# A change to a kernel

A Trainium2 kernel in raw Bass. Each change is traced through the code before it is run; then its result is given, and at the end why.

## The inputs

From the reference program:

~~~python
D_MODEL = 1024
BATCH = 1
SEQ = 256
DEPTH = 2
DEC_BATCH = 1
DEC_SEQ = 1024
PAST_LEN = 512
GRID_W = 64
DN_DK = 128
DN_DV = 128
DN_HEADS = (D_MODEL // 2) // DN_DV
DN_WIDTH = DN_HEADS * DN_DV
DN_CHUNK = 64
CONV_W = 3
SC_GROUPS = 4
SC_WIDTH = D_MODEL // 4
FO_GROUPS = 4
FO_GROUP_W = (D_MODEL // 4) // FO_GROUPS
FO_WIDTH = FO_GROUPS * FO_GROUP_W
D_MIX = DN_WIDTH + SC_WIDTH + FO_WIDTH
IN_SPLITS = (3 * DN_WIDTH, DN_WIDTH, DN_HEADS, DN_HEADS, DN_HEADS, DN_HEADS,
             SC_WIDTH, SC_WIDTH, SC_WIDTH, FO_WIDTH)
D_IN = sum(IN_SPLITS)
N_EXPERTS = 16
EC_CAPACITY = 2
D_EXPERT = 1024
N_MOD = 6
RMS_EPS = 1e-6
POS_BASE = 10000.0
kernel_name = 'hybrid_deltanet_conv_fourier_ec_diffusion_step'
_drawn_inputs = setup_inputs
def setup_inputs(seed: int = 0) -> dict:
    key = jax.random.key(seed)
    ks = jax.random.split(key, 24)
    f32 = jnp.float32
    nrm = lambda k, shape, s: jax.random.normal(k, shape, f32) * s
    dt = jnp.exp(jax.random.uniform(ks[11], (DEPTH, 2, DN_HEADS), f32,
                                    minval=math.log(1e-3), maxval=math.log(1e-1)))
    return {
        'x_prompt': nrm(ks[0], (BATCH, SEQ, D_MODEL), 1.0),
        'x_sample': nrm(ks[1], (DEC_BATCH, DEC_SEQ, D_MODEL), 1.0),
        'state_delta': nrm(ks[2], (DEC_BATCH, DEPTH, 2, DN_HEADS, DN_DK, DN_DV), DN_DK ** -0.5),
        'c': nrm(ks[3], (DEC_BATCH, D_MODEL), 1.0),
        'c_ctx': nrm(ks[4], (D_MODEL,), 1.0),
        'w_ada': nrm(ks[5], (DEPTH, D_MODEL, N_MOD * D_MODEL), 0.5 * D_MODEL ** -0.5),
        'b_ada': nrm(ks[6], (DEPTH, N_MOD * D_MODEL), 0.02),
        'norm1_w': 1.0 + nrm(ks[7], (DEPTH, D_MODEL), 0.02),
        'norm2_w': 1.0 + nrm(ks[8], (DEPTH, D_MODEL), 0.02),
        'w_in': nrm(ks[9], (DEPTH, D_MODEL, D_IN), D_MODEL ** -0.5),
        'dn_conv_w': nrm(ks[10], (DEPTH, CONV_W, 3 * DN_WIDTH), CONV_W ** -0.5),
        'dn_a_log': jnp.log(jax.random.uniform(ks[12], (DEPTH, 2, DN_HEADS), f32, minval=1.0, maxval=16.0)),
        'dn_dt_bias': jnp.log(jnp.expm1(dt)),
        'dn_norm_w': 1.0 + nrm(ks[13], (DEPTH, DN_DV), 0.02),
        'sc_conv_w': nrm(ks[14], (DEPTH, CONV_W, SC_WIDTH), CONV_W ** -0.5),
        'w_out': nrm(ks[15], (DEPTH, D_MIX, D_MODEL), D_MIX ** -0.5),
        'w_router': nrm(ks[16], (DEPTH, D_MODEL, N_EXPERTS), D_MODEL ** -0.5),
        'w_gate': nrm(ks[17], (DEPTH, N_EXPERTS, D_MODEL, D_EXPERT), D_MODEL ** -0.5),
        'w_up': nrm(ks[18], (DEPTH, N_EXPERTS, D_MODEL, D_EXPERT), D_MODEL ** -0.5),
        'w_down': nrm(ks[19], (DEPTH, N_EXPERTS, D_EXPERT, D_MODEL), D_EXPERT ** -0.5),
        'final_norm_w': 1.0 + nrm(ks[20], (D_MODEL,), 0.02),
    }
def setup_inputs(seed=0):
    import zlib
    import numpy as np
    out = dict(_drawn_inputs(seed))
    spreads = {}
    factors = {'state_delta': 5.7, 'norm2_w': 6.567, 'dn_norm_w': 8.0, 'final_norm_w': 2.945}
    for name, (base, spread) in spreads.items():
        noise = np.random.default_rng([zlib.crc32(name.encode()), seed]).standard_normal(out[name].shape)
        drawn = base * np.exp(spread * noise) if base else spread * noise
        out[name] = jnp.asarray(drawn.astype(out[name].dtype))
    for name, factor in factors.items():
        out[name] = (out[name] * factor).astype(out[name].dtype)
    return out
~~~

## The kernel

This version passes the check below. Parts that the changes do not touch are left out, as marked.

~~~python
from contextlib import ExitStack
import concourse.bass as bass
from concourse import mybir
F32 = mybir.dt.float32
BF16 = mybir.dt.bfloat16
U32 = mybir.dt.uint32
I32 = mybir.dt.int32
ALU = mybir.AluOpType
ACT = mybir.ActivationFunctionType
AX = mybir.AxisListType
ds = bass.ds
P = 128
D = 1024
KT = D // P
DEPTH = 2
LAT, CTX = 1024, 256
LT, CT = LAT // P, CTX // P
T = LT + CT
N = T * P
# ... lines 20 to 23 left out
EXPERTS = 16
CAPL, CAPC = 2 * LAT // EXPERTS, 2 * CTX // EXPERTS
CAP = CAPL + CAPC
LEVELS = [1, 2, 4, 8, 16, 32, 64]
EPS = 1e-6
BANK = 512
R_ADA, R_N1, R_N2, R_DNC, R_SCC, R_DNN = 0, 48, 56, 64, 100, 106
ROWS = 107
SH1, SC1, G1, SH2, SC2, G2 = 0, 8, 16, 24, 32, 40
Q_G, Q_NB, Q_B, Q_GC, Q_EG, Q_KEND, Q_END, Q_GL = range(8)
# ... lines 34 to 45 stand in the diff
        def sem(name):
            return ctx.enter_context(nc.semaphore(name))
        ring = sb("ring", [P, 6 * 4096])
        hT = ring[:, 0:KT * N].rearrange("p (k n) -> p k n", k=KT)
        yT = ring[:, KT * N:2 * KT * N]
        hw = ring[:, 2 * KT * N:].rearrange("p (j k c) -> p j k c", j=4, k=KT)
        area = sb("area", [P, 19200])
# ... lines 53 to 56 left out
        def pair(at):
            return area[:, at:at + 2560].rearrange("p (d c n) -> p d c n", d=2, n=P)
# ... lines 59 to 65 stand in the diff
            view = pair_of[:, 0, a:b, :]
            return bass.AP(view.tensor, view.offset, [view.ap[0], (2 * s, (b - a) * P // (2 * s)), (N + s, 2), (1, s)])
        def blocks(ap, s):
            return ap.rearrange("p c n -> p (c n)").rearrange("p (a h n) -> p a h n", h=2, n=s)
        spare = [area[:, at:at + N] for at in range(6400, 16640, N)]
        oo = area[:, 8960:10240].rearrange("p (c n) -> p c n", n=P)
        chain = sb("chain", [P, 4, 4, P])
        cst = sb("cst", [P, NCONST])
        ident, ones, triF, triB, strictF, strictB = (cst[:, P * i:P * i + P] for i in range(6))
# ... lines 75 to 78 left out
        eps_col = cst[:, P * 17:P * 17 + 1]
        qscale_col = cst[:, P * 17 + 1:P * 17 + 2]
        middle_col = cst[:, P * 17 + 2:P * 17 + 3]
        LM = sb("LM", [P, T, P])
# ... lines 83 to 88 left out
        A1 = sb("A1", [P, KT, 2])
        A2 = sb("A2", [P, KT, 2])
# ... lines 91 to 99 stand in the diff
        def ada_buffers(region):
            cut = region.rearrange("p (i k c) -> p i k c", i=5, k=KT)
            return [cut[:, 0], cut[:, 1]], cut[:, 2], cut[:, 3:5].rearrange("p i k c -> p (i k) c")
        ada_w = yT[:, 4 * N:4 * N + 4096].rearrange("p (k c) -> p k c", k=KT)
        ada_rows = yT[:, 4 * N + 4096:8 * N].rearrange("p (g c) -> p g c", g=2)
# ... lines 105 to 107 left out
                                               for i in range(4))
        hs = sb("hs", [P, 8, 2, T])
# ... lines 110 to 116 stand in the diff
        curi = sb("curi", [P, 2, 2], U32)
        xt = [area[:, 1024 * i:1024 * i + 1024] for i in range(2)]
# ... lines 119 to 146 left out
        QUARTERS, QW = P // CAPC, D // (P // CAPC)
# ... lines 148 to 153 left out
        ps = ctx.enter_context(nc.psum_tensor("ps", [P, 8 * BANK], F32))
        PAB = [ps[:, 0:N], ps[:, 4 * BANK:4 * BANK + N]]
        GATE_TILES = [b // P for a, b in SPANS]
        GATE_ROWS = ps[:, 7 * BANK:8 * BANK]
        FILL = [ps[:, 3 * BANK:4 * BANK], ps[:, 7 * BANK:8 * BANK]]
# ... lines 159 to 163 left out
        def chunks(ap):
            return ap.rearrange("p (c n) -> p c n", n=P)
        def spread(col, n):
            return col.unsqueeze(len(col.shape)).to_broadcast(list(col.shape) + [n])
        def over(mat, n):
            return mat.unsqueeze(1).to_broadcast([P, n, P])
        local = []
        def lsem(name):
            s = sem(name)
            local.append(s)
            return s
        stored = lsem("stored")
        dve_step, pool_step = lsem("dve_step"), lsem("pool_step")
        shared = [lsem(f"phase_count{i}") for i in range(28)]
        (consts_in, pos_in, cond_ps, cond_ready, ada0_ps, row_pos_ps, pos_added, vectors_ps,
         vectors_ready, mod_rows_ready, mod_cols_ps) = shared[0:11]
        ada0_in, cond_zero = shared[11:15], shared[15]
        (gate_weights_in, xn_ready, x_squares, xnT_ps, hT_dve, hT_act, inv_ms, inv_rms, gate_rows_ps, gate_rows_sb) = (
# ... lines 182 to 189 stand in the diff
         h2_act, x2_squares, x2_inv_ms, x2_inv_rms, logits_exp, logits_max, mix_added, lists_ready,
         first_token_set, diag2_ready, g2_ps, logit_rows_ps, logit_rows_sb) = shared[0:20] + shared[22:24]
        x2_in = shared[20:22]
        (norm_w_in, y_squares, y_inv_ms, y_inv_rms, y_ready) = shared[0:5]
        hs_ready, hcw_ready, conv0 = (lsem(x) for x in (
            "hs_ready", "hcw_ready", "conv0"))
        ada_in = [lsem("ada_in0"), lsem("ada_in1")]
        ada_rows_sb, ada_rows_ps, ada_ps = lsem("ada_rows_sb"), lsem("ada_rows_ps"), lsem("ada_ps")
        ks_ps, vprime, vnew_ps, vnew_sb, upd_ps, o_half, o_done = (lsem(x) for x in (
            "ks_ps", "vprime", "vnew_ps", "vnew_sb", "upd_ps", "o_half", "o_done"))
# ... lines 200 to 212 stand in the diff
        ring_landed = [sem(f"ring_landed{i}") for i in range(6)]
        ring_free = [sem(f"ring_free{i}") for i in range(6)]
        epoch = []
        for b in range(2):
            e = {n: sem(f"{n}{b}") for n in (
# ... lines 218 to 223 left out
        ep_arrive = [sem(f"ep_arrive{b}") for b in range(2)]
        ep_go = [{x: sem(f"ep_go_{x}{b}") for x in ("pe", "act", "dve")} for b in range(2)]
        scattered = [sem("scattered_lat"), sem("scattered_ctx")]
# ... lines 227 to 245 left out
        def aff_tile(t):
            j, at = (t, 0) if t < 4 else (t - 4, 32) if t < LT else (t - LT, 64)
# ... lines 248 to 264 left out
        def meet(eng, who):
            eng.drain().then_inc(arrive, 1)
            eng.wait_ge(go[who], 1)
            eng.sem_clear(go[who])
# ... lines 269 to 295 left out
        ys_t = y_sample[0].rearrange("(t p) d -> t p d", p=P)
# ... lines 297 to 303 stand in the diff
            def load_ring(slot, e):
# ... lines 305 to 309 left out
            def take(s):
                sp.wait_ge(s, 1)
                sp.sem_clear(s)
# ... lines 313 to 348 left out
            for l in range(DEPTH):
# ... lines 350 to 359 left out
                if l == 0:
                    sp.wait_ge(cond_zero, 2)
                    first_weights()
                    for t in range(LT):
                        sp.wait_ge(pos_added, 2 * (t + 1))
                        sp.dma_start(xres_t[t], x0[t]).then_inc(x_kept, 16)
                    sp.dma_start(xres[LAT:N, :], x_prompt[0]).then_inc(x_kept, 16)
# ... lines 367 to 372 left out
                meet(sp, "sp")
                def head(h, following):
                    for s in range(2):
                        sp.dma_start(chain[:, s, 0], sd[ds(l * 8 + h + 4 * s, 1)].rearrange("a k v -> (a k) v")
# ... lines 377 to 382 stand in the diff
                    take(hw_free[0])
# ... lines 384 to 386 left out
                    sp.wait_ge(x_kept, 16 * (LT + 1))
                    sp.wait_ge(state_ready, 4 * CT)
# ... lines 389 to 465 left out
        def _(pe):
            mm = nc.tensor.matmul
            def transposes(dst, src, n=P):
                return nc.tensor.transpose(dst, src, ident[0:src.shape[0], 0:src.shape[0]])
# ... lines 470 to 498 left out
            def project(j, dst, part=range(KT)):
                for k in part:
                    for a, b in SPANS:
                        last = mm(dst[:, a:b], hw[:, j, k, :], hT[:, k, a:b], start=(k == 0), stop=(k == KT - 1))
                return last
            for l in range(DEPTH):
# ... lines 505 to 510 left out
                for t in range(T + 1):
                    if t < T:
                        pe.wait_ge(xn_ready, t + 1)
                        for k in range(KT):
                            if t >= 2 and t % 2 == 0 and k % 4 == 0:
                                pe.wait_ge((hT_act, hT_dve)[k // 4], 2 * t)
                            at = 2 * P * k + P * (t % 2)
# ... lines 518 to 534 left out
                    elif t > GATE_TILES[0]:
                        first_q(0, 2)
# ... lines 537 to 542 stand in the diff
                       start=True, stop=True)
                meet(pe, "pe")
                with nc.Fori(0, HEADS, engines=(mybir.EngineType.PE,), hint_back_edge=True) as h:
                    def ada_products(g):
                        pe.wait_ge(ada_in[g], 16)
                        for k in range(KT):
                            q = k % 4
# ... lines 550 to 575 stand in the diff
                        for _ in range(min(n, len(z_steps))):
                            k, half = z_steps.pop(0)
                            a, b = SPANS[half]
                            last = mm(FILL[half], hw[:, 3, k, :], hT[:, k, a:b], start=(k == 0), stop=(k == KT - 1))
# ... lines 580 to 598 stand in the diff
                                      start=True, stop=True)
                        last.then_inc(gram_ps, 1)
                    z_fill(4)
                    for g, (a, b) in enumerate(SETS):
                        pe.wait_ge(decayed, g + 1)
# ... lines 604 to 607 left out
                    pe.wait_ge(silu_done, 3)
                    for g, (a, b) in enumerate(SETS):
                        for cc in range(a, b):
                            last = transposes(chunks(BACK[g])[:, cc - a], chunks(v_silu)[:, cc])
                        last.then_inc(vtok_ps, 1)
# ... lines 613 to 675 left out
                    pe.wait_ge(fill_out, 3)
                    pe.wait_ge(qk_masked, 2)
# ... lines 678 to 684 stand in the diff
                                pe.wait_ge(state_ready, PREV[n] + 1)
                            elif x == 3:
# ... lines 687 to 695 left out
                        if step == 0:
                            pe.wait_ge(ada_rows_sb, 2)
                            pe.wait_ge(u_merged, 3 * len(LEVELS))
# ... lines 699 to 714 left out
                    for m in range(8):
                        last = transposes(chunks(FILL[m // 4])[:, m % 4], ada_rows[:, m // 4, P * (m % 4):P * (m % 4) + P])
                    last.then_inc(ada_ps, 1)
# ... lines 718 to 729 stand in the diff
                    for j in range(4):
                        n = 4 * t + j
# ... lines 732 to 778 left out
                for t in range(2):
# ... lines 780 to 788 left out
                    at = rest * BANK
# ... lines 790 to 799 left out
                def mix_part(i, half, ks):
                    at = (2 * (i % 2) + half) * BANK
# ... lines 802 to 869 left out
                def gather_T(b):
                    E = epoch[b]
# ... lines 872 to 885 left out
                with nc.Fori(0, EXPERTS // 2, engines=(mybir.EngineType.PE,), hint_back_edge=True) as i:
                    for b in range(2):
                        E = epoch[b]
                        pe.wait_ge(E["xe_sb"], 10)
                        for m in range(KT):
# ... lines 891 to 896 left out
                            for i in range(2):
                                at = (4 + m % 2) * BANK + CAP * i
# ... lines 899 to 911 left out
                        for half in range(2):
                            arrived(4 + half)
                            at = (6 + half) * BANK
# ... lines 915 to 918 left out
                        for k in range(KT):
                            for j in range(QUARTERS):
                                at = QW * (j % 2)
# ... lines 922 to 933 left out
        def _(act):
# ... lines 935 to 963 left out
            for l in range(DEPTH):
                for t in range(T + 1):
# ... lines 966 to 973 left out
                    if t >= 2 and t % 2 == 0:
                        u, s = t - 2, int(t - 2 >= LT)
                        act.wait_ge(xnT_ps, u + 2)
                        for k in range(4):
                            f(hT[:, k, P * u:P * u + 2 * P], ps[:, 2 * P * k:2 * P * k + 2 * P], ACT.Identity,
                              scale=A1[:, k, s:s + 1], bias=mod[:, SH1 + k, s:s + 1]).then_inc(hT_act, 1)
# ... lines 980 to 988 left out
                f(gs[:, Q_B], gate[:, 0:8], ACT.Exp, scale=-1.0).then_inc(gate_exp, 1)
                f(alog[:, 0, :], alog[:, 0, :], ACT.Exp).then_inc(gate_exp, 1)
                act.wait_ge(gate_abs, 1)
                f(gate_gc, gate_gc, ACT.Exp, scale=-1.0).then_inc(gate_log, 1)
                act.wait_ge(gate_abs, 2)
                f(gate_gl, gate_eg, ACT.Ln).then_inc(gate_log, 1)
                def squares(finished):
                    for n, cc in finished:
                        act.wait_ge(o_done, n + 1)
                        f(PP[:, cc], oo[:, cc], ACT.Square, accum_out=small[:, cc:cc + 1]).then_inc(o_sq, 1)
                with act.Fori(0, HEADS) as h:
                    def silu(j):
                        act.wait_ge(conv_done, j + 1)
                        dst = (kq[:, :, 1], kq[:, :, 0], chunks(v_silu))[j]
# ... lines 1003 to 1012 stand in the diff
                                act.wait_ge(gate_sums, 2)
# ... lines 1014 to 1024 stand in the diff
                                act.wait_ge(x_kept, 16 * (LT + 1))
                        f(spare[j], PAB[1 - j % 2], ACT.Copy, scale=hcw[:, 3 + j:4 + j]).then_inc(conv0, 1)
# ... lines 1027 to 1039 stand in the diff
                            last = f(vtok[:, cc], chunks(BACK[g])[:, cc - a], ACT.Copy, scale=key_norm[:, cc:cc + 1])
                        last.then_inc(vtok_ready, 1)
                    for i in range(6):
                        for g, (a, b) in enumerate(SETS):
                            act.wait_ge(prod_ps, 3 * i + g + 1)
                            f(PP[:, a:b], chunks(PROD[g])[:, 0:b - a], ACT.Copy).then_inc(prod_sb, 1)
                        for g, (a, b) in enumerate(SETS[0:3 if i < 5 else 0]):
                            act.wait_ge(back_ps, 3 * i + g + 1)
                            f(RS[:, a:b], chunks(BACK[g])[:, 0:b - a], ACT.Copy).then_inc(back_sb, 1)
                        if i == 0:
                            act.wait_ge(fill_ps, 1)
                            for half in range(2):
                                f(zT[:, 512 * half:512 * half + 512], FILL[half], ACT.Silu).then_inc(z_out, 1)
# ... lines 1053 to 1076 left out
                    f(small[:, 20:20 + T], small[:, 10:10 + T], ACT.Sqrt).then_inc(o_rms, 1)
                    meet(act, "act")
                for t in range(2):
# ... lines 1080 to 1085 stand in the diff
                    act.wait_ge(branch_ps, 4 * t + 3)
                    act.sem_inc(hw_free[1], 1)
                    f(spare[4 + t], PAB[0], ACT.Copy).then_inc(branch_act, 1)
                for n in range(4):
# ... lines 1090 to 1096 left out
                    else:
                        f(YF(t)[:, 0:HT], dst.rearrange("p (c n) -> p c n", n=256), ACT.Copy).then_inc(channel_dft_sb, 1)
# ... lines 1099 to 1109 left out
                for i in range(T):
# ... lines 1111 to 1127 left out
                    for k in range(KT if s else 4):
                        f(h2T[i % 2][:, k, :], ps[:, 4 * BANK + P * k:4 * BANK + P * k + P], ACT.Identity,
                          scale=A2[:, k, s:s + 1], bias=mod[:, SH2 + k, s:s + 1]).then_inc(h2_act, 1)
# ... lines 1131 to 1140 left out
                def modulate(b):
                    E = epoch[b]
                    act.wait_ge(E["xe_ps"], 1)
                    for k in range(4):
                        f(xeT[b][:, k, 0:CAPL], ps[:, P * k:P * k + P], ACT.Identity, scale=A2[:, k, 0:1],
                          bias=mod[:, SH2 + k, 0:1]).then_inc(E["xe_sb"], 1)
                modulate(0)
                with act.Fori(0, EXPERTS // 2):
                    for b in range(2):
                        E = epoch[b]
# ... lines 1151 to 1172 left out
        def _(dve):
# ... lines 1174 to 1209 left out
            for l in range(DEPTH):
# ... lines 1211 to 1259 left out
                with dve.Fori(0, HEADS) as h:
                    step.reset()
                    v.memset(chain[:, 2:4, 0], 0.0).then_inc(ctx_zero, 1)
                    v.tensor_copy(hs[:, 0:2].rearrange("p q d t -> p (q d) t"), gs[:, 0:2].rearrange(
                        "p q (d h) t -> p (q d) (h t)", d=2)[:, :, ds(h * T, T)]).then_inc(hs_ready, 1)
# ... lines 1265 to 1270 stand in the diff
                            ins = v.scalar_tensor_tensor(out=dst[:, lo + 1:hi], in0=src[:, lo:hi - 1],
                                                         scalar=hcw[:, j:j + 1], in1=dst[:, lo + 1:hi],
                                                         op0=ALU.mult, op1=ALU.add)
                        step(ins)
                        for lo, hi in SEGS:
                            ins = v.scalar_tensor_tensor(out=dst[:, lo:hi - 1], in0=src[:, lo + 1:hi],
                                                         scalar=hcw[:, 6 + j:7 + j], in1=dst[:, lo:hi - 1],
# ... lines 1278 to 1298 stand in the diff
                        v.tensor_tensor(MT[:, a:b], src[:, :, 0], LM[:, a:b], ALU.mult)
                        v.tensor_tensor(QK[:, 0, a:b], src[:, :, 1], DM[:, a:b], ALU.mult).then_inc(decayed, 1)
                    def merge_u(i, s, g, a, b):
# ... lines 1302 to 1304 left out
                        v.copy_predicated(both_ways(U, a, b, s), over(partner[i], b - a),
                                          blocks(chunks(PROD[g])[:, 0:b - a], s)).then_inc(u_merged, 1)
                    def merge_d(i, s, g, a, b):
# ... lines 1308 to 1310 left out
                        v.copy_predicated(both_ways(DD, a, b, s), over(partner[i], b - a),
                                          blocks(chunks(BACK[g])[:, 0:b - a], s)).then_inc(d_merged, 1)
# ... lines 1313 to 1340 left out
                    for stp, live in SCAN:
# ... lines 1342 to 1355 left out
                        for n, x, cc in live:
                            dve.wait_ge(upd_ps, n + 1)
                            v.scalar_tensor_tensor(out=chain[:, x, 0], in0=chain[:, x, 0],
                                                   scalar=hs[:, Q_GL, x % 2, cc:cc + 1], in1=XB(x)[:, P:2 * P],
                                                   op0=ALU.mult, op1=ALU.add).then_inc(state_ready, 1)
                            dve.wait_ge(o_half, n + 1)
# ... lines 1362 to 1368 stand in the diff
                    v.tensor_tensor(oo, oo, spread(small[:, 20:20 + T], P), ALU.mult).then_inc(o_normed, 1)
                    dve.wait_ge(ada_ps, 1)
                    for g in range(2):
                        step(v.tensor_reduce(ada_cols[:, 4 * g:4 * g + 4], FILL[g].rearrange(
# ... lines 1373 to 1516 left out
                def modulate(b):
                    E = epoch[b]
# ... lines 1519 to 1530 left out
                with dve.Fori(0, EXPERTS // 2) as i:
                    for b in range(2):
                        E = epoch[b]
                        for m in range(KT):
                            dve.wait_ge(E["gate_sb"], m + 1)
                            at = (4 + m % 2) * BANK + CAP
# ... lines 1537 to 1567 left out
        def _(pool):
            g = nc.gpsimd
            def ada_tile(buf, prod, sums, at, done, done0, chain_sem, n0):
# ... lines 1571 to 1576 left out
                for s in range(2):
# ... lines 1578 to 1580 left out
                    g.tensor_tensor(sums[:, at + s, :], prod[:, 0], prod[:, 1], ALU.add).then_inc(done, 1)
                    pool.wait_ge(done, done0 + s + 1)
                return n
            for l in range(DEPTH):
# ... lines 1585 to 1602 stand in the diff
                    g.tensor_tensor(QK[:, 1], QK[:, 0], over(triB, T), ALU.mult).then_inc(qk_masked, 1)
                    pool.wait_ge(qk_masked, 1)
                    g.tensor_tensor(QK[:, 0], QK[:, 0], over(triF, T), ALU.mult).then_inc(qk_masked, 1)
# ... lines 1606 to 1616 left out
                def gather(b, e):
                    E = epoch[b]
# ... lines 1619 to 1632 left out
                with pool.Fori(0, EXPERTS // 2) as i:
                    for b in range(2):
                        E, O = epoch[b], epoch[1 - b]
# ... lines 1636 to 1672 left out
def _constants():
# ... lines 1674 to 1676 left out
    parts = [row == col, np.ones((P, P)), row <= col, row >= col, row > col, row < col]
    beside = (row // 2 == col // 2) & (row != col)
    parts += [beside & (col % 2 == 0), beside & (col % 2 == 1), beside & ((col % 4 == 0) | (col % 4 == 3))]
    parts += [(row // (2 * s) == col // (2 * s)) & (row // s != col // s) for s in LEVELS[1:]]
    ang = 2 * np.pi * np.outer(i % 64, i % 64) / 64
# ... lines 1682 to 1687 stand in the diff
        ang = 2 * np.pi * (np.outer(np.arange(n), np.arange(n)) % n) / n
        return (np.stack([np.cos(ang), -np.sin(ang)]) / np.sqrt(n * 64)).astype(np.float32)
    quarter = D // 4
    omega = 10000.0 ** (-np.arange(quarter, dtype=np.float64) / quarter)
    def pos(n):
        a = np.arange(n)[:, None] * omega
        return np.concatenate([np.sin(a), np.cos(a)], axis=1).astype(np.float32)
# ... lines 1695 to 1715 left out
~~~

## The check

Each version is built for the chip and then run in the instruction-level simulator with its race detector on. The run must end, and the outputs must be finite and agree with the reference within bounds. A version can fail by a data race, a semaphore race, a deadlock, NaN or inf, wrong values, a read of memory that it has not written, or a refusal by the build. The simulator fills memory that was never written with NaN and refuses most reads of bytes that still belong to an earlier tile. The race detector takes semaphore waits and drains, with what follows from them, as order. Queue order serves between TensorE's matmuls and transposes, except in the row-tile case below; on another engine it does not order a compute instruction's write after an earlier compute instruction's read, whatever the distance. It also counts as data races, when nothing orders them, two engines on one PSUM bank and 32-partition quadrant, reads included; two matmuls from different row tiles of one tiling mode into one bank and quadrant; and two Pool instructions in which different Q7 cores both read or both write the same 16 partitions, the cores being counted from each operand's start partition. A wait on an engine's compute instruction covers its earlier compute instructions. Most reads of SBUF or PSUM bytes last written under another tensor's name are refused, padding included.

## Change 1, to the kernel above

~~~diff
--- before.py
+++ after.py
@@ -34,12 +34,13 @@
 SPANS = [(0, 512), (512, 1024), (1024, 1280)]
 GROUPS = [(0, 4), (4, 8), (8, 10)]
 SEGS = [(0, LAT), (LAT, N)]
-NCONST = 128 * (6 + 3 + len(LEVELS) - 1 + 2) + 3 + EXPERTS
+NCONST = 128 * (6 + 3 + len(LEVELS) - 1 + 2) + 3 + 48 + EXPERTS
 def trunk(nc, x_prompt, x_sample, state_delta, c, c_ctx, w_ada, b_ada, norm1_w, norm2_w, w_in, dn_conv_w,
           dn_a_log, dn_dt_bias, dn_norm_w, sc_conv_w, w_out, w_router, w_gate, w_up, w_down, final_norm_w,
           consts, dft_lat, dft_ctx, pos_row, pos_col, row_select, y_prompt, y_sample, new_state):
     xres = nc.dram_tensor("xres", (N, D), F32, kind="Internal").ap()
     xnorm = nc.dram_tensor("xnorm", (N, D), F32, kind="Internal").ap()
+    cumulated = nc.dram_tensor("cumulated", (2, T, P), F32, kind="Internal").ap()
     with ExitStack() as ctx:
         def sb(name, shape, dt=F32):
             return ctx.enter_context(nc.sbuf_tensor(name, shape, dt))
@@ -59,7 +60,7 @@
         U = area[:, 6400:8960].rearrange("p (d c n) -> p d c n", d=2, n=P)
         DD = area[:, 8960:11520].rearrange("p (d c n) -> p d c n", d=2, n=P)
         DM, MT, RS, PP = (area[:, at:at + N].rearrange("p (c n) -> p c n", n=P) for at in (11520, 12800, 14080, 15360))
-        LL, GT, QK = pair(11520), pair(16640), pair(16640)
+        GB, QK = pair(16640), pair(16640)
         D2, U2 = RS, PP
         v_silu = area[:, 2560:3840]
         def both_ways(pair_of, a, b, s):
@@ -91,9 +92,11 @@
         g1b = sb("g1b", [P, 2, D])
         crow = g1b[0:16, 0, 0:P]
         modrow = g1b[:].rearrange("p s d -> p (s d)")
+        cum_rows = g1b[0:32 + T, 1, 0:P]
         w48 = sb("w48", [P, KT, 48])
         w16, wr = w48[:, :, 0:32], w48[:, :, 16:48]
         quarter_sum = cst[:, NCONST - EXPERTS:NCONST]
+        query_rows, key_rows = (cst[:, at:at + 32] for at in (P * 17 + 3, P * 17 + 19))
         gate_rows = LM[:].rearrange("p c n -> p (c n)")
         logit_rows = area[:, 16256:16384]
         alog = sb("alog", [P, 2, 8])
@@ -110,7 +113,7 @@
         key_norm, key_scale = hs[:, Q_B, 0], hs[:, Q_B, 1]
         hcw = sb("hcw", [P, 16])
         small = sb("small", [P, 64])
-        key_log, query_floor = small[:, 40:40 + T], small[:, 50:50 + T]
+        key_square, query_floor = small[:, 40:52], small[:, 52:64]
         tw = sb("tw", [P, 2, 17])
         ix = sb("ix", [P, 2, 17], U32)
         cur = sb("cur", [P, 2, 2])
@@ -182,8 +185,8 @@
             shared[16:24] + shared[26:28])
         row_pos_sb, mod_ready = lsem("row_pos_sb"), lsem("mod_ready")
         (states_in, o_ms, o_rms, o_normed, oT_ps, conv_done, kv_ps, qk_squares, square_sums_ps, key_scaled,
-         vtok_ps, silu_done, key_log_ready, key_norms_ready, vtok_ready, state_ready, floor_ready, tri_gates,
-         betas_ready, exponent_ps, decay_ready, gram_ps, decayed, u_ready, d_ready, qk_masked) = shared[0:26]
+         vtok_ps, silu_done, key_square_ready, key_norm_ready, vtok_ready, state_ready, floor_ready, exponents_ready,
+         betas_ready, key_scale_ready, decay_ready, gram_ps, decayed, u_ready, d_ready, qk_masked) = shared[0:26]
         (tables_in, w_out_in, branch_ps, channel_dft_ps, position_dft_ps, g1_ps, branch_act,
          channel_dft_sb, middle_tap, g1_ready, sine_ready, branch_dve, diag_ready, halves_folded) = shared[0:14]
         (mix_ps, x2T_ps, logits_ps, aff_rows_ps, lists_ps, mix_gated, x2_normed, aff_ready, h2_dve,
@@ -200,13 +203,16 @@
         gate_exp, gate_abs, gate_log, gate_dve, gate_sum_ps, gate_sums, gate_exps, o_sq, fill_ps = (lsem(x) for x in (
             "gate_exp", "gate_abs", "gate_log", "gate_dve", "gate_sum_ps", "gate_sums", "gate_exps", "o_sq", "fill_ps"))
         fill_out, z_out, ctx_zero = lsem("fill_out"), lsem("z_out"), lsem("ctx_zero")
+        cum_rows_out, cum_rows_sb, cum_kept, cum_in = (lsem(x) for x in (
+            "cum_rows_out", "cum_rows_sb", "cum_kept", "cum_in"))
+        square_rows_ps, square_rows_sb = lsem("square_rows_ps"), lsem("square_rows_sb")
         mt_ps, lm_ready, u_ps, u_merged, d_merged, back_ps, back_sb, prod_ps, prod_sb = (lsem(x) for x in (
             "mt_ps", "lm_ready", "u_ps", "u_merged", "d_merged", "back_ps", "back_sb", "prod_ps", "prod_sb"))
         pairs_set, u2_ready, d2_ready = lsem("pairs_set"), lsem("u2_ready"), lsem("d2_ready")
         tile_in = [lsem(f"tile_in{t}") for t in range(T)]
         tile_out = [lsem(f"tile_out{i}") for i in range(4)]
         rows_in = lsem("rows_in")
-        arrive, x_kept = sem("arrive"), sem("x_kept")
+        arrive, x_kept, next_q_ps = sem("arrive"), sem("x_kept"), sem("next_q_ps")
         go = {x: sem(f"go_{x}") for x in ("pe", "act", "dve", "sp")}
         hw_landed, hw_free = [sem("hw_landed"), sem("hz_landed")], [sem("hw_free"), sem("hz_free")]
         ada_landed, ada_free = sem("ada_landed"), sem("ada_free")
@@ -297,7 +303,10 @@
         gate = ps[:, 7 * BANK:7 * BANK + 16 * T].rearrange("p (t j) -> p j t", j=16)
         gate_cum = FILL[1][:, 256:256 + 2 * T].rearrange("p (d t) -> p d t", d=2)
         gate_total = FILL[1][:, 256 + 2 * T:256 + 4 * T].rearrange("p (d t) -> p d t", d=2)
-        square_sums = FILL[1][:, 256 + 4 * T:256 + 6 * T].rearrange("p (j t) -> p j t", j=2)
+        cum_rows_ps = FILL[1][0:32 + T, 0:P]
+        SQUARE_SPANS = [(3 * P * j, min(3 * P * j + 3 * P, N)) for j in range(4)]
+        square_rows = area[:, 12800:12800 + 3 * P]
+        square_turned = FILL[0][:, 0:3 * P].rearrange("p (r j x) -> p x j r", j=4, x=32)
         block = ctx.enter_context(nc.Block())
         @block.sync
         def _(sp):
@@ -377,6 +386,12 @@
                                      ).then_inc(states_in, 16)
                     for g in range(2):
                         if g:
+                            sp.wait_ge(cum_rows_sb, 1)
+                            for d in range(2):
+                                sp.dma_start(cumulated[d], cum_rows[32 * d:32 * d + T]).then_inc(cum_kept, 16)
+                            sp.wait_ge(cum_kept, 32)
+                            sp.dma_start(GB.rearrange("p d c n -> p (d c n)"), cumulated.rearrange(
+                                "(a d) c n -> a (d c n)", a=1).to_broadcast([P, 2 * N])).then_inc(cum_in, 16)
                             sp.wait_ge(ada_rows_ps, 1)
                         sp.dma_start(ada_w, w_ada[ds(l, 1), :, ds(h * (8 * P) + (16 + 4 * g) * P, 4 * P)].rearrange(
                             "a (k p) c -> p (a k) c", p=P)).then_inc(ada_in[g], 16)
@@ -537,6 +552,7 @@
                     if t == T - 1:
                         first_q(1, KT)
                 first_q(2, KT)
+                pe.sem_inc(next_q_ps, 1)
                 pe.wait_ge(gate_rows_sb, 3)
                 for u in range(T):
                     mm(ps[:, 7 * BANK + 16 * u:7 * BANK + 16 * u + 16], gate_rows[:, P * u:P * u + P], quarter_sum,
@@ -550,26 +566,33 @@
                             last = mm(FILL[0][32 * q:32 * q + 32, :], cond32[:, k, :], ada_w[:, k, :],
                                       start=(k < 4), stop=(k >= 4))
                         last.then_inc(ada_rows_ps, 1)
-                    for j in (1, 2):
-                        if j == 2:
-                            ada_products(0)
-                            pe.wait_ge(conv_done, 1)
-                        last = project(j, PAB[1 - j % 2], range(4))
-                        if j == 2:
-                            pe.wait_ge(gate_exps, 3)
-                            pe.wait_ge(qk_squares, 2)
-                            for q in range(2):
-                                for cc in range(T):
-                                    last = mm(square_sums[:, q, cc:cc + 1], chunks(spare[4 + q])[:, cc], ones[:, 0:1],
-                                              start=True, stop=True)
-                            last.then_inc(square_sums_ps, 1)
-                        last = project(j, PAB[1 - j % 2], range(4, KT))
-                        last.then_inc(kv_ps, 1)
-                        if j == 1:
-                            pe.wait_ge(hs_ready, 1)
-                            mm(gate_cum[:, 0], triF, hs[:, Q_G, 0], start=True, stop=True)
-                            mm(gate_cum[:, 1], triB, hs[:, Q_G, 1], start=True, stop=True)
-                            mm(gate_total, ones, hs[:, Q_G], start=True, stop=True).then_inc(gate_sum_ps, 1)
+                    last = project(1, PAB[0], range(4))
+                    pe.wait_ge(hs_ready, 1)
+                    for d in range(2):
+                        last = mm(cum_rows_ps[32 * d:32 * d + T], hs[:, Q_G, d], (triF, triB)[d], start=True, stop=True)
+                    last.then_inc(cum_rows_out, 1)
+                    mm(gate_cum[:, 0], triF, hs[:, Q_G, 0], start=True, stop=True)
+                    mm(gate_cum[:, 1], triB, hs[:, Q_G, 1], start=True, stop=True)
+                    mm(gate_total, ones, hs[:, Q_G], start=True, stop=True).then_inc(gate_sum_ps, 1)
+                    last = project(1, PAB[0], range(4, KT))
+                    last.then_inc(kv_ps, 1)
+                    ada_products(0)
+                    pe.wait_ge(conv_done, 1)
+                    last = project(2, PAB[1], range(3))
+                    pe.wait_ge(ada_rows_sb, 1)
+                    pe.wait_ge(qk_squares, 2)
+                    for q, selector in ((4, query_rows), (5, key_rows)):
+                        for j, (a, b) in enumerate(SQUARE_SPANS):
+                            last = mm(FILL[0][32 * j:32 * j + 32, 0:b - a], selector, spare[q][:, a:b],
+                                      start=(q == 4), stop=(q == 5))
+                    last.then_inc(square_rows_ps, 1)
+                    last = project(2, PAB[1], range(3, 4))
+                    pe.wait_ge(square_rows_sb, 1)
+                    for r in range(3):
+                        last = transposes(FILL[0][:, P * r:P * r + P], square_rows[:, P * r:P * r + P])
+                    last.then_inc(square_sums_ps, 1)
+                    last = project(2, PAB[1], range(4, KT))
+                    last.then_inc(kv_ps, 1)
                     head_weights(1)
                     z_steps = [(k, half) for k in range(KT) for half in range(2)]
                     def z_fill(n):
@@ -580,19 +603,13 @@
                         if not z_steps:
                             last.then_inc(fill_ps, 1)
                     pe.wait_ge(conv_done, 2)
-                    pe.wait_ge(tri_gates, 2)
-                    for a, b in SPANS:
-                        for d in range(2):
-                            last = mm(PAB[0][:, a:b], (strictF, strictB)[d],
-                                      GT[:, d].rearrange("p c n -> p (c n)")[:, a:b], start=(d == 0), stop=(d == 1))
-                    last.then_inc(exponent_ps, 1)
-                    pe.wait_ge(ada_rows_sb, 1)
-                    pe.wait_ge(key_log_ready, 1)
-                    z_fill(3)
                     pe.wait_ge(silu_done, 2)
-                    pe.wait_ge(decay_ready, 1)
+                    pe.wait_ge(floor_ready, 1)
+                    pe.wait_ge(key_square_ready, 1)
+                    pe.wait_ge(gate_exps, 3)
                     for g, (a, b) in enumerate(SETS):
                         if g == 2:
+                            z_fill(3)
                             pe.wait_ge(conv_done, 3)
                         for cc in range(a, b):
                             last = mm(GRAM[g][:, 256 * (cc - a):256 * (cc - a) + 256], kq[:, cc, 0], kq[:, cc],
@@ -678,7 +695,7 @@
                     pe.wait_ge(ctx_zero, 1)
                     def next_q(k, span):
                         a, b = SPANS[span]
-                        mm(PAB[1][:, a:b], hw[:, 0, k, :], hT[:, k, a:b], start=(k == 0), stop=(k == KT - 1))
+                        return mm(PAB[1][:, a:b], hw[:, 0, k, :], hT[:, k, a:b], start=(k == 0), stop=(k == KT - 1))
                     for step, live in SCAN:
                         for n, x, cc in live:
                             if step:
@@ -718,12 +735,15 @@
                     for cc in range(T):
                         last = transposes(chunks(PAB[0])[:, cc], oo[:, cc])
                     last.then_inc(oT_ps, 1)
-                    for k in range(KT - 3, KT):
+                    next_q(KT - 3, 1).then_inc(arrive, 1)
+                    for k in range(KT - 2, KT):
                         next_q(k, 1)
                     for k in range(LT - CT, KT):
                         next_q(k, 0)
-                        next_q(k, 2)
-                    meet(pe, "pe")
+                        last = next_q(k, 2)
+                    last.then_inc(next_q_ps, 1)
+                    pe.wait_ge(go["pe"], 1)
+                    pe.sem_clear(go["pe"])
                 for t in range(2):
                     if t:
                         head_weights(0)
@@ -1003,10 +1023,14 @@
                         f(dst, chunks(spare[j]), ACT.Silu).then_inc(silu_done, 1)
                         if j < 2:
                             act.wait_ge(silu_done, j + 1)
+                            if j == 1:
+                                act.wait_ge(betas_ready, 1)
                             f(chunks(spare[4 + j]), kq[:, :, 1 - j], ACT.Square).then_inc(qk_squares, 1)
                     for j in range(3):
                         if j == 0:
                             act.wait_ge(hcw_ready, 1)
+                            act.wait_ge(next_q_ps, 1)
+                            act.sem_clear(next_q_ps)
                         else:
                             silu(j - 1)
                             if j == 2:
@@ -1014,11 +1038,12 @@
                                 f(hs[:, Q_EG], hs[:, Q_GC], ACT.Exp).then_inc(gate_exps, 1)
                                 f(hs[:, Q_END], hs[:, Q_END], ACT.Exp).then_inc(gate_exps, 1)
                                 f(hs[:, Q_GL], gate_total, ACT.Exp).then_inc(gate_exps, 1)
-                                act.wait_ge(floor_ready, 1)
-                                f(key_log, square_sums[:, 1], ACT.Ln, bias=eps_col).then_inc(key_log_ready, 1)
-                                act.wait_ge(key_log_ready, 1)
-                                f(key_norm, key_log, ACT.Exp, scale=0.5).then_inc(key_norms_ready, 1)
-                                f(key_scale, key_log, ACT.Exp, scale=-1.0).then_inc(key_norms_ready, 1)
+                                act.wait_ge(square_rows_ps, 1)
+                                f(square_rows, FILL[0][:, 0:3 * P], ACT.Copy).then_inc(square_rows_sb, 1)
+                                act.wait_ge(exponents_ready, 3)
+                                f(DM, GB[:, 0], ACT.Exp).then_inc(decay_ready, 1)
+                                act.wait_ge(key_square_ready, 1)
+                                f(key_norm, key_square[:, 0:T], ACT.Sqrt).then_inc(key_norm_ready, 1)
                             act.wait_ge(kv_ps, j)
                             if j == 2:
                                 act.sem_inc(hw_free[0], 1)
@@ -1027,13 +1052,11 @@
                         if j == 1:
                             act.wait_ge(ada_rows_ps, 1)
                             f(ada_rows[:, 0], FILL[0], ACT.Copy).then_inc(ada_rows_sb, 1)
-                    act.wait_ge(exponent_ps, 1)
-                    f(DM, chunks(PAB[0]), ACT.Exp).then_inc(decay_ready, 1)
                     silu(2)
                     for g, (a, b) in enumerate(SETS):
                         act.wait_ge(mt_ps, g + 1)
                         f(LM[:, a:b], chunks(PROD[g])[:, 0:b - a], ACT.Copy).then_inc(lm_ready, 1)
-                    act.wait_ge(key_norms_ready, 1)
+                    act.wait_ge(key_norm_ready, 1)
                     for g, (a, b) in enumerate(SETS):
                         act.wait_ge(vtok_ps, g + 1)
                         for cc in range(a, b):
@@ -1080,6 +1103,9 @@
                     if t:
                         act.wait_ge(branch_ps, 4 * t)
                         act.wait_ge(branch_dve, 2)
+                    else:
+                        act.wait_ge(next_q_ps, 1)
+                        act.sem_clear(next_q_ps)
                     f(spare[0], PAB[1], ACT.Copy).then_inc(branch_act, 1)
                     act.wait_ge(branch_dve, 2 * t + 1)
                     f(spare[2], spare[1], ACT.Copy, scale=cols[:, R_SCC + 2 + t:R_SCC + 3 + t]).then_inc(middle_tap, 1)
@@ -1265,6 +1291,13 @@
                     v.tensor_copy(hcw[:, 0:9], cols[:, ds(h + R_DNC, 33)][:, 0:33:4]).then_inc(hcw_ready, 1)
                     dve.wait_ge(hcw_ready, 1)
                     for j in range(3):
+                        if j == 1:
+                            dve.wait_ge(cum_rows_out, 1)
+                            v.tensor_copy(cum_rows, cum_rows_ps).then_inc(cum_rows_sb, 1)
+                            dve.wait_ge(gate_sum_ps, 1)
+                            v.tensor_copy(hs[:, Q_GC], gate_cum).then_inc(gate_sums, 1)
+                            dve.wait_ge(gate_sums, 1)
+                            v.tensor_tensor(hs[:, Q_END], gate_total, hs[:, Q_GC], ALU.subtract).then_inc(gate_sums, 1)
                         dve.wait_ge(conv0, j + 1)
                         src, dst = PAB[1 - j % 2], spare[j]
                         for lo, hi in SEGS:
@@ -1278,21 +1311,24 @@
                                                          op0=ALU.mult, op1=ALU.add)
                         ins.then_inc(conv_done, 1)
                         if j == 1:
-                            dve.wait_ge(gate_sum_ps, 1)
-                            v.tensor_copy(hs[:, Q_GC], gate_cum).then_inc(gate_sums, 1)
-                            dve.wait_ge(gate_sums, 1)
-                            v.tensor_tensor(hs[:, Q_END], gate_total, hs[:, Q_GC], ALU.subtract).then_inc(gate_sums, 1)
+                            dve.wait_ge(exponents_ready, 2)
+                            v.tensor_tensor(GB[:, 0], GB[:, 0], GB[:, 1], ALU.min).then_inc(exponents_ready, 1)
+                            dve.wait_ge(betas_ready, 1)
+                            dve.wait_ge(decay_ready, 1)
+                            step(v.tensor_tensor(LM[:], LM[:], DM, ALU.mult))
                             dve.wait_ge(square_sums_ps, 1)
-                            v.tensor_scalar(query_floor, square_sums[:, 0], EPS, EPS * P, ALU.add, ALU.mult
-                                            ).then_inc(floor_ready, 1)
-                            dve.wait_ge(key_norms_ready, 2)
+                            v.tensor_scalar(key_square.rearrange("p (j r) -> p j r", j=4), square_turned[:, 0], EPS, None,
+                                            ALU.add).then_inc(key_square_ready, 1)
+                            dve.wait_ge(key_square_ready, 1)
+                            v.reciprocal(key_scale, key_square[:, 0:T]).then_inc(key_scale_ready, 1)
+                            v.tensor_scalar(query_floor.rearrange("p (j r) -> p j r", j=4), square_turned[:, 16], EPS, EPS * P,
+                                            ALU.add, ALU.mult).then_inc(floor_ready, 1)
+                            dve.wait_ge(key_scale_ready, 1)
+                            step(v.tensor_tensor(LM[:], LM[:], spread(key_scale, P), ALU.mult))
                             v.tensor_tensor(hs[:, Q_NB], hs[:, Q_NB], key_scale.unsqueeze(1).to_broadcast([P, 2, T]), ALU.mult
                                             ).then_inc(key_scaled, 1)
                             dve.wait_ge(key_scaled, 1)
                             v.tensor_tensor(hs[:, Q_KEND], hs[:, Q_END], hs[:, Q_NB], ALU.mult).then_inc(key_scaled, 1)
-                    dve.wait_ge(betas_ready, 1)
-                    dve.wait_ge(decay_ready, 1)
-                    step(v.tensor_tensor(LM[:], LM[:], DM, ALU.mult))
                     for g, (a, b) in enumerate(SETS):
                         dve.wait_ge(gram_ps, g + 1)
                         src = GRAM[g][:, 0:256 * (b - a)].rearrange("p (c j n) -> p c j n", j=2, n=P)
@@ -1362,7 +1398,7 @@
                             v.tensor_tensor(oo[:, cc], XB(x)[:, 0:P], oo[:, cc], ALU.add).then_inc(o_done, 1)
                     dve.wait_ge(o_done, NSCAN)
                     dve.wait_ge(o_sq, T)
-                    step(v.scalar_tensor_tensor(out=small[:, 10:10 + T], in0=small[:, 0:T], scalar=1.0 / P, in1=query_floor,
+                    step(v.scalar_tensor_tensor(out=small[:, 10:10 + T], in0=small[:, 0:T], scalar=1.0 / P, in1=query_floor[:, 0:T],
                                                 op0=ALU.mult, op1=ALU.add))
                     v.reciprocal(small[:, 10:10 + T], small[:, 10:10 + T]).then_inc(o_ms, 1)
                     dve.wait_ge(o_rms, 1)
@@ -1585,18 +1621,18 @@
                 meet_pool(pool)
                 with pool.Fori(0, HEADS):
                     pool.wait_ge(hs_ready, 1)
-                    for d in range(2):
-                        g.tensor_tensor(GT[:, d], over((triF, triB)[d], T), spread(hs[:, Q_G, d], P), ALU.mult
-                                        ).then_inc(tri_gates, 1)
                     for pairs in (D2, U2):
                         g.tensor_copy(pairs, over(ident, T)).then_inc(pairs_set, 1)
-                    pool.wait_ge(silu_done, 2)
-                    g.tensor_copy(U.rearrange("p d c n -> p (d c) n"), over(ident, 2 * T)).then_inc(u_ready, 1)
-                    pool.wait_ge(key_scaled, 1)
                     g.tensor_tensor(LM[:], over(strictB, T), spread(hs[:, Q_NB, 0], P), ALU.mult).then_inc(pool_step, 1)
                     g.tensor_tensor(MT, over(strictF, T), spread(hs[:, Q_NB, 1], P), ALU.mult).then_inc(pool_step, 1)
                     pool.wait_ge(pool_step, 2)
                     g.tensor_tensor(LM[:], LM[:], MT, ALU.add).then_inc(betas_ready, 1)
+                    pool.wait_ge(cum_in, 16)
+                    pool.wait_ge(gate_sums, 1)
+                    for d in range(2):
+                        g.tensor_tensor(GB[:, d], GB[:, d], spread(hs[:, Q_GC, d], P), ALU.subtract).then_inc(exponents_ready, 1)
+                    pool.wait_ge(silu_done, 2)
+                    g.tensor_copy(U.rearrange("p d c n -> p (d c) n"), over(ident, 2 * T)).then_inc(u_ready, 1)
                     pool.wait_ge(silu_done, 3)
                     g.tensor_copy(DD.rearrange("p d c n -> p (d c) n"), over(ident, 2 * T)).then_inc(d_ready, 1)
                     pool.wait_ge(u_merged, 3 * 3)
@@ -1682,6 +1718,7 @@
     same = row // 64 == col // 64
     parts += [np.cos(ang) * same, np.sin(ang) * same]
     parts += [np.full((P, 1), EPS), np.full((P, 1), -0.5 * np.log(P)), (-1.0) ** row / np.sqrt(LAT * 64)]
+    parts += [np.zeros((P, 16)), np.ones((P, 16)), np.zeros((P, 16))]
     parts += [row % 32 == np.arange(EXPERTS)[None, :]]
     consts = np.concatenate([p.astype(np.float32) for p in parts], axis=1)
     def dft(n):
~~~

### Trace

1. The diff in order.
 - Constants: `NCONST` gains 48 columns. A DRAM tensor `cumulated` (2, T, P) is added.
 - `LL`/`GT` go and `GB` takes their area at 16640, shared with `QK`. `cum_rows` is a view of `g1b`, and `query_rows`/`key_rows` are views of `cst`. `key_square`/`query_floor` become 12 columns each of `small`.
 - Semaphores: `cum_rows_out`, `cum_rows_sb`, `cum_kept`, `cum_in`, `square_rows_ps`, `square_rows_sb` and `next_q_ps` are new, and several are renamed.
 - PSUM: `cum_rows_ps` is in `FILL[1]` (bank 7), and `square_turned` is in `FILL[0]` (bank 3).
 - SP: stores the rows and broadcasts them into `GB`.
 - PE: the j loop is unrolled, row matmuls and transposes are added, the exponent matmuls go, and the meeting at the head's end is split.
 - ACT: square rows copied, `DM` taken from `GB`, key norm by Sqrt, `next_q_ps` waits and clears.
 - DVE: cumulated rows copied early, then min, decay and key scale.
 - Pool: betas first, then the subtraction in `GB`.
 - `_constants`: 48 columns of zeros, ones, zeros.

2. Constants. The counted blocks are 6+3+6+2 = 17, so the three single columns are at 17P..17P+2 and the new 48 start at 17P+3. `query_rows` covers 17P+3..17P+34, which is 16 zeros then 16 ones. `key_rows` covers 17P+19..17P+50, which is ones then zeros. `quarter_sum` is still the last 16. Growth is 192 bytes per partition.

3. Square rows. `SQUARE_SPANS` = (0,384), (384,768), (768,1152), (1152,1280). Query sums go to rows 16..31 of each 32-row strip with `start=(q == 4)`, and key sums are added on rows 0..15 with `stop=(q == 5)`. Each strip j is its own quadrant, so the clear in one strip leaves the others alone. After the transposes, column 128r+32j+x is chunk 3j+r, and `square_turned[:, 0]` is key while `[:, 16]` is query.
 Is anything read unwritten? Strip 3 writes only 128 of 384 columns, but `ada_products(0)` wrote `FILL[0]` over 512 columns in all four quadrants just before. The leftovers become chunks 10 and 11, and users take `0:T`. That closes.

4. Bank 3 ordering. PE waits `ada_rows_sb` 1 before the square matmuls, and ACT's copy of `ada_rows` gives it. ACT copies `square_rows` after `square_rows_ps`, and PE transposes after `square_rows_sb`. DVE reads after `square_sums_ps`, and `z_fill(3)` comes after PE's waits on `floor_ready` and `key_square_ready`. In between PE projects only into `PAB[1]`, banks 4 to 6. Bank 3 is ordered.

5. `cum_rows_ps` is `FILL[1][0:42, 0:128]`. The matmuls write rows 0..9 and 32..41, while DVE copies 0..41. Are rows 10..31 written? Before the loop `mm(ps[:, 7 * BANK + 16 * u:...` writes 128 partitions in columns 0..159, so in the first head they hold finite old values of the same tensor. SP takes only rows `32 * d:32 * d + T`. No unwritten read follows.

6. Bank 7 ordering. PE issues, in this order:
 - `last = mm(cum_rows_ps[32 * d:32 * d + T], ...)` for d = 0, 1
 - `last.then_inc(cum_rows_out, 1)`
 - `mm(gate_cum[:, 0], triF, ...)`, `mm(gate_cum[:, 1], ...)`
 - `mm(gate_total, ...).then_inc(gate_sum_ps, 1)`.
 `gate_cum` is `FILL[1][:, 256:276]` and `gate_total` is `FILL[1][:, 276:296]`. Both are in bank 7, on all four quadrants. No wait stands between `cum_rows_out` and these three matmuls.

7. DVE at j = 1 does `dve.wait_ge(cum_rows_out, 1)`, then `v.tensor_copy(cum_rows, cum_rows_ps)`, and only afterwards `dve.wait_ge(gate_sum_ps, 1)`. The copy reads bank 7, quadrants 0 and 1. May it overlap the `gate_cum` matmuls? The columns differ (0..127 against 256..295), but the Trainium skill's PSUM page says a matmul write and a VectorE read on one bank and quadrant collide even at disjoint columns.

8. Does another path order the pair? One direction needs DVE to know that `gate_total` finished. Its earlier waits in the head are `hcw_ready`, `conv0` 1 and its own steps. `conv0` 1 is ACT's copy of `PAB[1]` for j = 0, with `kv_ps` at 0 and `next_q_ps` from the previous head's end or the prologue, so it knows nothing of this head's `gate_total`. `kv_ps` 1 comes after the gate matmuls, but it reaches DVE only through `conv0` 2, waited on after the copy.
 The other direction needs PE to wait for the copy before `gate_cum`. `cum_rows_sb` is waited on by SP in the printed lines, and PE's only wait nearby is `hs_ready`, which precedes the row matmuls. Neither direction is ordered, in the first head and in each of the others. The finding stands.

9. Later bank 7 users. DVE's `gate_cum` and `gate_total` reads follow `gate_sum_ps`, and ACT's `gate_total` read follows `gate_sums` 2. Fills there follow `gate_exps` 3. So those are guarded, and only the early copy lacks its guard.

10. `GB`. SP waits `cum_kept` 32, the full count of two stores, before reading `cumulated`. Pool waits `cum_in` 16 and `gate_sums` 1. DVE takes the min after `exponents_ready` 2, ACT exponentiates after 3, and Pool's `QK` comes much later, by way of lines left out. No cycle appears: SP's chain needs `cum_rows_sb`, which needs only PE's early matmuls.

11. `next_q_ps`. ACT waits 1 and clears, and PE increments again at the end of the head, after waits on ACT's work of that head. The prologue's bare `pe.sem_inc` is followed by `meet(pe, "pe")`, which drains before ACT enters the loop. The increment of `arrive` is on a matmul, so it covers the `oT` transposes before it. The matmuls behind it touch only banks 4 to 6, and ACT's read there waits for `next_q_ps`.

12. Ranking. The unordered pair in bank 7, quadrants 0 and 1, between DVE's copy of `cum_rows_ps` and PE's `gate_cum`/`gate_total` matmuls, is met in the first head of layer 0, before any output. It does not depend on values. The other places traced close. The forecast is a data race reported as a PSUM bank conflict.

Verdict before the run: it fails with a data race (chance of passing: 6 in 100).

### Result

The version failed with a data race.

~~~text
PsumBankConflict: PSUM bank conflict (core 0): DVE READ(ps) and the earlier PE WRITE(ps) both use PSUM bank 7, partitions 0-31, and nothing orders them: the earlier instruction is PE instruction #214 and engine DVE is only synchronized with PE instructions through #211.
Prior Instruction I-964 :  PE Matmult out=[dt.float32@ps_set+3860:[[4096, 128], [1, 20]]] in=[dt.float32@hs_set:[[160, 128], [1, 20]], dt.float32@cst_set+128:[[2243, 128], [1, 128]]] start_tensor_calc=True stop_tensor_calc=True tile_size=(128, 128) tile_position=(0, 0)  update:S[gate_sum_ps]++1
Current Instruction I-6267 : DVE TensorCopy wait:S[cum_rows_out]>=1 out=[dt.float32@g1b_set+1024:[[2048, 42], [1, 128]]] in=[dt.float32@ps_set+3584:[[4096, 42], [1, 128]]]  update:S[cum_rows_sb]++1
~~~

## Trying a fix

Step 8 found this. DVE I-6267 (`cum_rows_sb`) reads bank 7 after `cum_rows_out`; DVE knows PE only through #211, while I-964, the `gate_total` matmul that increments `gate_sum_ps`, is #214. A repair can put the copy after `gate_sum_ps`; PE then needs no wait.

~~~diff
--- before.py
+++ after.py
@@ -1294,6 +1294,6 @@
                         if j == 1:
                             dve.wait_ge(cum_rows_out, 1)
+                            dve.wait_ge(gate_sum_ps, 1)
                             v.tensor_copy(cum_rows, cum_rows_ps).then_inc(cum_rows_sb, 1)
-                            dve.wait_ge(gate_sum_ps, 1)
                             v.tensor_copy(hs[:, Q_GC], gate_cum).then_inc(gate_sums, 1)
                             dve.wait_ge(gate_sums, 1)
~~~

The copy now follows all five early matmuls into bank 7, and the next printed PE writes there follow `gate_exps` 3, which rests on DVE's later `gate_sums`. PE reaches `gate_sum_ps` after `hs_ready` without waiting for this copy, so the moved wait closes no cycle. The starts clear only written-bits, so columns 0..127 keep the row sums. The remaining risk is a second fault in the square rows, `GB` or the split meeting, where some users are left out. Chance of passing: 84 in 100.

The patched version passed the check.

The pass confirms that the order now given to DVE's copy and PE's gate matmuls satisfies the check; the patched version was not run on a chip. The patch cures the race with one moved wait and keeps the whole change. It gives up the overlap of the copy, and of SP's stores behind it, with those matmuls. `pe.wait_ge(cum_rows_sb, 1)` before `mm(gate_cum[:, 0], ...)` is another place, not tried here, which would hold PE instead.

## Why change 1 failed

The deciding rule, in the message and the Trainium skill's PSUM page, is that two engines may not be on one bank and quadrant unordered, whatever the columns. Before the change, DVE first read the gate sums after `gate_sum_ps`, and PE's next printed writes to bank 7 waited for `gate_exps` 3.

A chip would be harmed when the accesses overlap: the skill says that a collision raises an error and that colliding reads mostly get wrong data, here the rows behind `GB`.

The trace in hindsight. The trace's forecast was right. Step 8 decided it, and the message's synchronization count confirms it. Steps 6 and 7 had the right bank, columns and quadrants; the message names partitions 0-31 only, though the 42-row copy also reaches the next quadrant. Step 2's layout agrees with the printed width: 17 × 128 + 3 + 48 + 16 = 2243. Step 10 rested partly on left-out lines, for the later `QK` writes. It was also wrong that `cum_rows_sb` needs only PE's early matmuls: DVE makes that copy after its j = 0 convolution, which waits for `conv0` 1 from ACT, and that in turn waits for `next_q_ps`. For j = 0 neither needs a PE instruction of the same head, so no cycle follows. Step 1 placed both old tensors at 16640, but the old line has `LL` at 11520 and only `GT` at 16640. The patched version keeps the `GB`, square-row and `next_q_ps` code of the change, so the doubts closed in steps 3, 4, 10 and 11 gave no failure in the simulator.

To carry over. When a change adds an early copy out of a PSUM bank on its own semaphore, list every matmul issued into that bank and quadrant after the increment, at any columns, and look for an order for each, direct or through other engines: either the copy waits for that matmul, or that matmul waits for the copy.
